# A change to a kernel

A Trainium2 kernel in Tile. Each change is traced through the code before it is run; then its result is given, and at the end why.

## The inputs

From the reference program:

~~~python
D_MODEL = 1024
BATCH = 1
SEQ = 2048
DEPTH = 1
CHUNK = 128
D_MIX = D_MODEL
GA_GROUPS = 4
GA_WIDTH = D_MIX // 4
GA_HEAD = GA_WIDTH // GA_GROUPS
MB_HEADS = 4
MB_WIDTH = 3 * D_MIX // 8
MB_HEAD = MB_WIDTH // MB_HEADS
MB_CONV = 4
SC_HEADS = 6
SC_WIDTH = D_MIX - GA_WIDTH - MB_WIDTH
SC_HEAD = SC_WIDTH // SC_HEADS
EPS = 1e-6
IN_SPLITS = (GA_WIDTH,) * 3 + (MB_WIDTH,) * 5 + (MB_HEADS,) * 2 + (SC_WIDTH,) * 4
D_IN = sum(IN_SPLITS)
kernel_name = "hybrid_gmlp_mlstm_stickbreaking_block"
_first_inputs = setup_inputs
_narrow_inputs = setup_inputs
~~~

## The kernel

This version passes the check below.

~~~python
from contextlib import ExitStack, contextmanager
import concourse.bass as bass
import concourse.tile as tile
from concourse import mybir
from concourse.masks import make_identity
from concourse._compat import with_exitstack
F32 = mybir.dt.float32
F32R = mybir.dt.float32r
BF16 = mybir.dt.bfloat16
AF = mybir.ActivationFunctionType
ALU = mybir.AluOpType
AX = mybir.AxisListType
PSUM = bass.MemoryType.PSUM
DRAM = bass.MemoryType.DRAM
P = 128
SEQ = 2048
NT = SEQ // P
D = 1024
KT = D // P
EPS = 1e-6
BLOCKS = [5, 5, 6]
WMAX = 392
STK = -30
T5 = 6
BB = 6
OFF = dict(au=0, av=256, az=512, bq=768, bk=1152, bv=1536, bo=1920, bz=2304, bi=2688,
           cq=2696, ck=3080, cv=3464, cz=3848)
@with_exitstack
def hybrid_block_kernel(ctx: ExitStack, tc: tile.TileContext, x, c, norm_g, w_ada, b_ada, w_in,
                        ga_v_norm, ga_ws, ga_bs, mb_conv_w, mb_conv_b, mb_b_i, mb_b_f, mb_h_norm,
                        sc_q_norm, sc_k_norm, w_out, out):
    nc = tc.nc
    NBMAX = max(BLOCKS)
    HIGH = [-300]
    const = ctx.enter_context(tc.tile_pool(name="const", bufs=1))
    dram = ctx.enter_context(tc.tile_pool(name="scratch", bufs=1, space=DRAM))
    qkT_d = dram.tile([768, SEQ], F32, name="qkT_d")
    vb_d = dram.tile([SEQ, 4 * 97], F32, name="vb_d")
    gate_d = dram.tile([SEQ, 768], F32, name="gate_d")
    y_d = dram.tile([SEQ, 640], F32, name="y_d")
    ga_d = dram.tile([1, D], F32, name="ga_d")
    yb_d = dram.tile([P, 384], F32, name="yb_d")
    c_d = dram.tile([96, 4 * 97], F32, name="c_d")
    m_d = dram.tile([1, 64 * P], F32, name="m_d")
    k_d = [dram.tile([P, 2, SEQ], F32, name=f"k_d{p}") for p in range(3)]
    v_d = [dram.tile([P, NT, 2, P], F32, name=f"v_d{p}") for p in range(3)]
    vl_d = dram.tile([3 * NT, P], F32, name="vl_d")
    ident = const.tile([P, P], F32, name="ident")
    make_identity(nc, ident)
    fold = const.tile([P, 64], F32, name="fold")
    nc.vector.tensor_tensor(fold, ident[:, 0:64], ident[:, 64:128], ALU.add)
    neghalf = const.tile([P, 16], F32, name="neghalf")
    nc.gpsimd.memset(neghalf, -0.5)
    ones_sq = const.tile([P, P], F32, name="ones_sq")
    nc.vector.memset(ones_sq, 1.0)
    ones_row = ones_sq[0:1, :]
    prm = const.tile([P, 36], F32, name="prm")
    wsT = const.tile([P, 4, P], F32, name="wsT")
    vn_bc = const.tile([P, 256], F32, name="vn_bc")
    hn_bc = const.tile([P, 384], F32, name="hn_bc")
    bif_bc = const.tile([P, 2, 4], F32, name="bif_bc")
    c_act = const.tile([P, KT], F32, name="c_act")
    hscale = const.tile([P, D], F32, name="hscale")
    hshift = const.tile([P, D], F32, name="hshift")
    halo = const.tile([P, 6, 3], F32, name="halo")
    nc.gpsimd.memset(halo, 0.0)
    gates = const.tile([P, 2, NT, 4], F32, name="gates")
    vt_end = const.tile([P, 3, P], F32, name="vt_end")
    gT = const.tile([P, 64], F32, name="gT")
    ex = const.tile([P, 3, 64], F32, name="ex")
    decay = const.tile([P, 64], F32, name="decay")
    R_CW, R_CB, R_BS, R_GQ, R_GK = 0, 24, 30, 34, 35
    ps_ctx = ExitStack()
    pj_ctx = ExitStack()
    pproj = pj_ctx.enter_context(tc.tile_pool(name="pproj", bufs=3, space=PSUM, side="right"))
    pz = ps_ctx.enter_context(tc.tile_pool(name="pz", bufs=2, space=PSUM))
    pat = ps_ctx.enter_context(tc.tile_pool(name="pat", bufs=2, space=PSUM))
    pav = ps_ctx.enter_context(tc.tile_pool(name="pav", bufs=1, space=PSUM))
    lw = ExitStack()
    stg_p = lw.enter_context(tc.tile_pool(name="stg", bufs=2))
    wr_p = lw.enter_context(tc.tile_pool(name="wr", bufs=13))
    rs = ExitStack()
    rp = rs.enter_context(tc.tile_pool(name="rp", bufs=1, side="right"))
    stk = rs.enter_context(tc.tile_pool(name="stk", bufs=2, side="right"))
    tmp = rs.enter_context(tc.tile_pool(name="tmp", bufs=2, side="right"))
    Qst = rp.tile([P, NBMAX, 2, 2, P], F32R, name="Qst")
    @contextmanager
    def prio(off):
        p0 = tc.cur_priority
        tc.cur_priority = p0 + off
        yield
        tc.cur_priority = p0 + (tc.cur_priority - p0 - off)
    def flat(t):
        return t.rearrange("p a t -> p (a t)")
    def t512(name):
        return flat(tmp.tile([P, 4, P], F32, tag="t512", bufs=T5, name=name))
    xtiles = {}
    def load_x(i, j, halves=None):
        if halves is None:
            if j % 4 < 2:
                xt = tmp.tile([P, D], F32, tag="xt", name=f"xt{i}")
            else:
                xt = stk.tile([P, D], F32, tag="aT", bufs=3, name=f"xt{i}")
            nc.sync.dma_start(xt, x[0, i * P:(i + 1) * P, :])
            xtiles[i] = [[xt], None]
        else:
            for hh in range(2):
                nc.sync.dma_start(halves[hh], x[0, i * P:(i + 1) * P, hh * 512:(hh + 1) * 512])
            xtiles[i] = [halves, None]
    def rms_x(i):
        parts = xtiles[i][0]
        ssq = tmp.tile([P, 2], F32, tag="ssq", bufs=6, name=f"ssq{i}")
        for n, xp in enumerate(parts):
            junk = tmp.tile([P, D], BF16, tag="t512", bufs=T5, name=f"junk{i}_{n}")
            nc.scalar.activation(junk[:, :xp.shape[1]], xp, AF.Square, accum_out=ssq[:, n:n + 1])
        s0 = ssq[:, 0:1]
        if len(parts) == 2:
            nc.gpsimd.tensor_tensor(s0, s0, ssq[:, 1:2], ALU.add)
        nc.gpsimd.tensor_scalar(s0, s0, 1.0 / D, EPS, ALU.mult, ALU.add)
        nc.gpsimd.tensor_tensor(s0, s0, neghalf[:, 0:1], ALU.pow)
        xtiles[i][1] = s0
    def x_cols(i, c0, c1):
        parts = xtiles[i][0]
        return parts[0][:, c0:c1] if len(parts) == 1 else parts[c0 // 512][:, c0 % 512:(c1 - 1) % 512 + 1]
    def mod_x(i, c0, c1, eng=None):
        xc = x_cols(i, c0, c1)
        nc.vector.scalar_tensor_tensor(xc, xc, xtiles[i][1], hscale[:, c0:c1], ALU.mult, ALU.mult)
        (eng or nc.gpsimd).tensor_tensor(xc, xc, hshift[:, c0:c1], ALU.add)
    def vg_halves(i):
        return [tmp.tile([P, 2 * NBMAX * 64], F32, tag=tag, bufs=1, name=f"x{i}{tag}")[:, 0:512] for tag in ("va", "gu")]
    def get_x(i, j):
        load_x(i, j % 2)
        rms_x(i)
        for hh in range(len(xtiles[i][0])):
            w = D // len(xtiles[i][0])
            mod_x(i, hh * w, (hh + 1) * w)
    ntag = [0]
    split = {}
    def load_w(src, segs, kp):
        st = stg_p.tile([P, 2, WMAX], F32, tag="st", name=f"st{ntag[0]}_{kp}")
        o = 0
        for c0, w in segs:
            nc.sync.dma_start(st[:, :, o:o + w],
                              src[kp * 256:(kp + 1) * 256, c0:c0 + w].rearrange("(a p) f -> p a f", p=P))
            o += w
        return st
    def weights(src, segs, kps=range(KT // 2), staged=None):
        W = sum(w for _, w in segs)
        tiles = []
        key = segs[0][0]
        made = split.setdefault(key, {})
        for kp in kps:
            if kp * 2 in made:
                for k in (2 * kp, 2 * kp + 1):
                    wt = wr_p.tile([P, 2, WMAX], F32R, tag="wr", name=f"wr{ntag[0]}_{k}")
                    nc.sync.dma_start(wt[:, :, :W].bitcast(F32), made[k])
                    tiles.append(wt)
                continue
            st = staged[kp] if staged else load_w(src, segs, kp)
            for a in range(2):
                wt = wr_p.tile([P, 2, WMAX], F32R, tag="wr", name=f"wr{ntag[0]}_{kp}_{a}")
                nc.scalar.copy(wt[:, 0, :W], st[:, a, :W])
                (nc.vector if a == 0 else nc.gpsimd).tensor_tensor(
                    wt[:, 1, :W], st[:, a, :W], wt[:, 0, :W].bitcast(F32), ALU.subtract)
                made[2 * kp + a] = dram.tile([P, 2, W], F32, name=f"w_d{key}_{2 * kp + a}")
                nc.sync.dma_start(made[2 * kp + a], wt[:, :, :W].bitcast(F32))
                tiles.append(wt)
        ntag[0] += 1
        return tiles
    def c_segs(p):
        segs = [(OFF["cq"] + p * P, P), (OFF["ck"] + p * P, P), (OFF["cv"] + p * P, P)]
        return segs + [(OFF["bi"], 8)] if p == 0 else segs
    ht_p = lw.enter_context(tc.tile_pool(name="ht", bufs=1))
    hT = ht_p.tile([P, 2, KT, NBMAX * P], F32R, name="hT")
    wad_buf = [big[:, hh * 4:hh * 4 + 4, :] for big in
               [rp.tile([P, 8, 512], F32, tag=f"kv{n}", name=f"wad{n}") for n in range(2)] for hh in range(2)]
    rows = tmp.tile([36, P], F32, tag="t512", bufs=T5, name="rows")
    crow = tmp.tile([8, P], F32, tag="t512", bufs=T5, name="crow")
    brow = [stk.tile([P, 512], F32, tag="bb", bufs=BB, name=f"brow{n}") for n in range(4)]
    for n in (2, 0, 3, 1):
        nc.gpsimd.memset(brow[n], 0.0)
    g_bc = [stk.tile([P, 512], F32, tag="bb", bufs=BB, name=f"g_bc{n}") for n in range(2)]
    def ada_load(half):
        for n, c0 in enumerate((1024 + 512 * half, 512 * half)):
            for hh in range(2):
                nc.sync.dma_start(wad_buf[2 * n + hh], w_ada[0, 512 * hh:512 * hh + 512, c0:c0 + 512]
                                  .rearrange("(k p) f -> p k f", p=P))
    def ada(half):
        cs = slice(half * 512, half * 512 + 512)
        for n, c0 in enumerate((1024 + 512 * half, 512 * half)):
            pa = flat(pat.tile([P, 4, P], F32, tag="at", name=f"pada{half}_{n}"))
            acc = brow[c0 // 512]
            w0, w1 = wad_buf[2 * n], wad_buf[2 * n + 1]
            for k in range(6):
                nc.vector.scalar_tensor_tensor(acc, (w0 if k < 4 else w1)[:, k % 4, :], c_act[:, k:k + 1], acc,
                                               ALU.mult, ALU.add)
            for k in (6, 7):
                nc.tensor.matmul(pa, lhsT=c_act[:, k:k + 1].to_broadcast([P, P]), rhs=w1[:, k % 4, :],
                                 start=k == 6, stop=False)
            nc.tensor.matmul(pa, lhsT=ones_sq, rhs=acc, start=False, stop=True)
            if n == 0:
                nc.vector.scalar_tensor_tensor(hscale[:, cs], pa, 1.0, g_bc[half], ALU.add, ALU.mult)
            else:
                nc.scalar.copy(hshift[:, cs], pa)
    nc.sync.dma_start(crow, c.rearrange("o (k p) -> (o k) p", p=P))
    for n in (2, 0, 3, 1):
        nc.sync.dma_start(brow[n][0:1, :], b_ada[:, n * 512:(n + 1) * 512])
    ada_load(0)
    for n in range(2):
        nc.sync.dma_start(g_bc[n], norm_g[:, n * 512:(n + 1) * 512].broadcast_to([P, 512]))
    nc.gpsimd.dma_start(rows[R_CW:R_CW + 24, :], mb_conv_w.rearrange("o t (m p) -> (o t m) p", p=P))
    nc.gpsimd.dma_start(rows[R_CB:R_CB + 6, :], mb_conv_b.rearrange("o (m p) -> (o m) p", p=P))
    nc.gpsimd.dma_start(rows[R_BS:R_BS + 4, :], ga_bs.rearrange("o g p -> (o g) p"))
    for r, gsrc in ((R_GQ, sc_q_norm), (R_GK, sc_k_norm)):
        for hh in range(2):
            nc.gpsimd.dma_start(rows[r:r + 1, hh * 64:(hh + 1) * 64], gsrc)
    pcr = pat.tile([P, 4, P], F32, tag="at", name="pcr")
    nc.tensor.transpose(pcr[:, 0, 0:8], crow, ident[0:8, 0:8])
    sg0 = tmp.tile([P, KT], F32, tag="sg", bufs=1, name="sg0")
    nc.scalar.activation(sg0, pcr[:, 0, 0:8], AF.Sigmoid)
    nc.vector.tensor_tensor(c_act, pcr[:, 0, 0:8], sg0, ALU.mult)
    NB0 = BLOCKS[0]
    staged = {}
    for j in range(NB0):
        halves = None
        if j == 4:
            halves = vg_halves(4)
        elif j == 5:
            halves = [t512(f"x5_{hh}") for hh in range(2)]
        load_x(j, j, halves)
        if j < 2:
            staged[j] = load_w(w_in[0], c_segs(0), j)
    ada(0)
    for j in range(NB0):
        rms_x(j)
        if j == 0:
            wt0 = weights(w_in[0], c_segs(0), range(0, 2), staged)
    ada_load(1)
    pr = pat.tile([P, 4, P], F32, tag="at", name="pr")
    nc.tensor.transpose(pr[:, 0, 0:36], rows, ident[0:36, 0:36])
    nc.vector.tensor_copy(prm, pr[:, 0, 0:36])
    nc.vector.tensor_scalar(prm[:, R_GQ:R_GQ + 1], prm[:, R_GQ:R_GQ + 1], 0.125, None, ALU.mult)
    for j in (2, 3):
        staged[j] = load_w(w_in[0], c_segs(0), j)
    def hT_half(i, j, hh):
        cols = slice(j * P, (j + 1) * P)
        ks = slice(hh * 4, hh * 4 + 4)
        pt = (pat.tile([P, 4, P], F32, tag="at", name=f"pt{i}_{hh}") if i < BLOCKS[0] else
              pproj.tile([P, 512], F32, tag="proj", name=f"pt{i}_{hh}").rearrange("p (k t) -> p k t", k=4))
        for k in range(4):
            kk = hh * 4 + k
            nc.tensor.transpose(pt[:, k, :], x_cols(i, kk * P, (kk + 1) * P), ident)
        nc.scalar.copy(hT[:, 0, ks, cols], pt)
        nc.vector.tensor_tensor(hT[:, 1, ks, cols], pt, hT[:, 0, ks, cols].bitcast(F32), ALU.subtract)
    def proj_tc(ps, wt, j, W, ks=range(KT)):
        cols = slice(j * P, (j + 1) * P)
        for k in ks:
            nc.tensor.matmul(ps, lhsT=hT[:, 0, k, cols], rhs=wt[k][:, 0, :W], start=k == 0, stop=False)
            nc.tensor.matmul(ps, lhsT=hT[:, 0, k, cols], rhs=wt[k][:, 1, :W], start=False, stop=False)
            nc.tensor.matmul(ps, lhsT=hT[:, 1, k, cols], rhs=wt[k][:, 0, :W], start=False, stop=k == KT - 1)
            yield 3 * W / 2.4
    def c_proj(b, t0, nb, p):
        segs = c_segs(p)
        W = sum(w for _, w in segs)
        if t0 > 0:
            T0 = t0 * P
            for s0 in range(0, T0, 512):
                s1 = min(s0 + 512, T0)
                nc.sync.dma_start(Kst[:, :, s0:s1].bitcast(F32), k_d[p][:, :, s0:s1])
                nc.sync.dma_start(Vst[:, s0 // P:s1 // P].bitcast(F32), v_d[p][:, s0 // P:s1 // P])
        with prio(HIGH[0]):
            wt = weights(w_in[0], segs)
        for j in range(nb):
            ps = pproj.tile([P, 512], F32, tag="proj", name=f"pc{p}_{t0 + j}")
            yield from proj_tc(ps[:, :W], wt, j, W)
            nxt = c_evac(b, t0, p, j, ps)
            next(nxt)
            if j > 0:
                run(prev)
            prev = nxt
        run(prev)
    late = []
    v_before = {}
    def values(pool_after, act_after):
        b, p, i, dv, vt = late.pop(0)
        with tc.issue_after(pool_after.ins):
            nc.gpsimd.tensor_tensor(dv, dv, vt, ALU.subtract)
        dv2 = dv.rearrange("p (h d) -> p h d", h=2)
        with tc.issue_after(act_after.ins):
            nc.scalar.copy(Vst[:, i, :, 0:64], dv2)
        nc.gpsimd.tensor_tensor(Vst[:, i, :, 64:128], dv2, Vst[:, i, :, 0:64].bitcast(F32), ALU.subtract)
        if b < len(BLOCKS) - 1:
            nc.sync.dma_start(v_d[p][:, i], Vst[:, i].bitcast(F32))
    def c_evac(b, t0, p, j, ps):
        i = t0 + j
        if p == 0:
            nc.vector.tensor_tensor(gates[:, :, i, :], ps[:, 384:392].rearrange("p (a h) -> p a h", a=2),
                                    bif_bc, ALU.add)
        sq = tmp.tile([P, 4, 64], F32, tag="sq", bufs=1, name=f"sq{p}_{i}")
        nc.scalar.activation(sq.rearrange("p a d -> p (a d)"), ps[:, 0:256], AF.Square)
        rr = tmp.tile([P, 4], F32, tag="rr", name=f"rr{p}_{i}")
        nc.vector.tensor_reduce(rr, sq, AX.X, ALU.add)
        nc.gpsimd.tensor_scalar(rr, rr, 1.0 / 64, EPS, ALU.mult, ALU.add)
        rr_pow = nc.gpsimd.tensor_tensor(rr, rr, neghalf[:, 0:4], ALU.pow)
        dv = tmp.tile([P, P], F32, tag="dv", bufs=4, name=f"dv{p}_{i}")
        if i == 0:
            nc.gpsimd.memset(dv[0:1, :], 0.0)
        else:
            nc.sync.dma_start(dv[0:1, :], v_before[p][P - 1:P, :])
        vt = vt_end[:, p, :] if j == BLOCKS[b] - 1 else tmp.tile([P, P], F32, tag="vt", bufs=4, name=f"vt{p}_{i}")
        v_copy = nc.scalar.copy(vt, ps[:, 256:384])
        nc.sync.dma_start(dv[1:P, :], vt[0:P - 1, :])
        nc.sync.dma_start(vl_d[p * NT + i:p * NT + i + 1, :], vt[P - 1:P, :])
        v_before[p] = vt
        late.append((b, p, i, dv, vt))
        if j >= 2:
            values(rr_pow, v_copy)
        qk = tmp.tile([P, 4, 2, 64], F32, tag="t512", bufs=T5, name=f"qk{p}_{i}")
        nc.vector.tensor_tensor(qk, ps[:, 0:256].rearrange("p (a d) -> p a d", a=4).unsqueeze(2)
                                .to_broadcast([P, 4, 2, 64]),
                                rr.unsqueeze(2).unsqueeze(3).to_broadcast([P, 4, 2, 64]), ALU.mult)
        yield
        pt = pat.tile([P, 4, P], F32, tag="at", name=f"pq{p}_{i}")
        for a in range(4):
            nc.tensor.transpose(pt[:, a, :], qk[:, a].rearrange("p r d -> p (r d)"), ident)
        ks = Kst[:, :, i * P:(i + 1) * P]
        gq, gk = prm[:, R_GQ:R_GQ + 1], prm[:, R_GK:R_GK + 1]
        nc.scalar.activation(ks, pt[:, 2:4, :], AF.Copy, scale=gk)
        nc.scalar.activation(Qst[:, j, 0], pt[:, 0:2, :], AF.Copy, scale=gq)
        nc.vector.scalar_tensor_tensor(ks[64:128], pt[64:128, 2:4, :], gk[64:128], ks[64:128].bitcast(F32),
                                       ALU.mult, ALU.subtract)
        nc.vector.scalar_tensor_tensor(Qst[:, j, 1], pt[:, 0:2, :], gq, Qst[:, j, 0].bitcast(F32),
                                       ALU.mult, ALU.subtract)
        if b < len(BLOCKS) - 1:
            nc.sync.dma_start(k_d[p][:, :, i * P:(i + 1) * P], ks.bitcast(F32))
    def stick(p, t0, nb):
        units = []
        for j in range(nb):
            for h in range(2):
                s1 = t0 + j + 1
                while s1 > 0:
                    s0 = (s1 - 1) // 4 * 4
                    units.append((t0 + j, j, h, s0, s1))
                    s1 = s0
        carry = {}
        acc = {}
        outs = {}
        st = {}
        vlast = {}
        front_act, front_pool = [None], [None]
        def front(u):
            i, j, h, s0, s1 = u
            w = (s1 - s0) * P
            nm = f"{p}_{i}_{h}_{s0}"
            z = pz.tile([P, 512], F32, tag="z", name=f"z{nm}")
            kk = Kst[:, h, s0 * P:s1 * P]
            nc.tensor.matmul(z[:, :w], lhsT=Qst[:, j, 0, h, :], rhs=kk, start=True, stop=False)
            nc.tensor.matmul(z[:, :w], lhsT=Qst[:, j, 1, h, :], rhs=kk, start=False, stop=True)
            bb = stk.tile([P, 512], F32, tag="bb", bufs=BB, name=f"bb{nm}")
            front_act[0] = nc.scalar.activation(bb[:, :w], z[:, :w], AF.Sigmoid, scale=-1.0)
            if s1 == i + 1:
                front_pool[0] = nc.gpsimd.affine_select(out=bb[:, w - P:w], in_=bb[:, w - P:w], pattern=[[-1, P]],
                                        compare_op=ALU.is_gt, fill=1.0, base=0, channel_multiplier=1)
                if h == 0:
                    vlast[i] = stk.tile([P, P], F32, tag="vlast", name=f"vlast{p}_{i}")
                    nc.sync.dma_start(vlast[i], vl_d[p * NT + i:p * NT + i + 1, :].broadcast_to([P, P]))
            rev = bb[:, 0:w][:, ::-1]
            nc.vector.tensor_tensor_scan(rev, rev, rev, carry.get((i, h), 1.0), ALU.mult, ALU.bypass)
            carry[i, h] = bb[:, 0:1]
            st[u] = [bb, None]
            return 2 * w / 2.4
        def middle(u):
            i, j, h, s0, s1 = u
            nm = f"{p}_{i}_{h}_{s0}"
            bb = st[u][0]
            nb_ = s1 - s0
            at = pat.tile([P, 4, P], F32, tag="at", name=f"at{nm}")
            for s in range(nb_):
                nc.tensor.transpose(at[:, s, :], bb[:, s * P:(s + 1) * P], ident)
            aT = stk.tile([P, 4, 2, P], F32R, tag="aT", bufs=3, name=f"aT{nm}")
            nc.scalar.copy(aT[:, :nb_, 0, :], at[:, :nb_, :])
            nc.vector.tensor_tensor(aT[:, :nb_, 1, :], at[:, :nb_, :], aT[:, :nb_, 0, :].bitcast(F32), ALU.subtract)
            st[u][1] = aT
            return nb_ * 109
        def back(u):
            i, j, h, s0, s1 = u
            aT = st.pop(u)[1]
            if s1 == i + 1:
                acc[i, h] = pav.tile([P, 4, P], F32, tag="av", name=f"av{p}_{i}_{h}")[:, 0:2, :]
            av = acc[i, h]
            nb_ = s1 - s0
            for s in range(nb_ - 1, -1, -1):
                nc.tensor.matmul(flat(av), lhsT=Vst[:, s0 + s, h, :], rhs=flat(aT[:, s]),
                                 start=(s0 + s == i), stop=(s0 + s == 0))
            if s0 == 0:
                t1 = stk.tile([P, P], F32, tag="avs", name=f"avs{p}_{i}_{h}")
                nc.scalar.copy(t1, av[:, 1, :])
                t2 = stk.tile([P, P], F32, tag="avt", name=f"avt{p}_{i}_{h}")
                nc.vector.tensor_tensor(t2, av[:, 0, :], t1, ALU.add)
                outs[i, h] = t2
            return nb_ * 109
        def fin(u):
            i, j, h, s0, s1 = u
            if s0 != 0 or h != 1:
                return 0
            py = flat(pat.tile([P, 4, P], F32, tag="at", name=f"py{p}_{i}"))
            for hh in range(2):
                nc.tensor.matmul(py[:, hh * 64:(hh + 1) * 64], lhsT=outs.pop((i, hh)), rhs=fold, start=True, stop=True)
            yc = stk.tile([P, P], F32, tag="yc", bufs=1, name=f"yc{p}_{i}")
            nc.vector.tensor_tensor(yc, py[:, 0:P], vlast.pop(i), ALU.add)
            nc.sync.dma_start(y_d[i * P:(i + 1) * P, 256 + p * P:256 + (p + 1) * P], yc)
            return 430
        N = len(units)
        for n in range(N + 3):
            for lag, fn in ((0, front), (1, middle), (2, back), (3, fin)):
                if 0 <= n - lag < N:
                    yield fn(units[n - lag])
            if late and n >= 2:
                values(front_pool[0], front_act[0])
    def stick_cost(t0, nb):
        return sum(2 * ((i + 1) * (2 * P / 2.4 + 218) + 215) for i in range(t0, t0 + nb))
    def bqk_proj(t0, nb, half):
        with prio(HIGH[0]):
            wt = weights(w_in[0], [(OFF["bq"] + half * 384, 384)])
        n = nb * P // 2
        for mm in range(3):
            m = half * 3 + mm
            for q in range(2):
                ps = pproj.tile([P, 512], F32, tag="proj", name=f"pb{m}_{t0}_{q}")
                mc = slice(mm * P, (mm + 1) * P)
                tcs = slice(q * n, (q + 1) * n)
                for k in range(KT):
                    nc.tensor.matmul(ps[:, :n], lhsT=wt[k][:, 0, mc], rhs=hT[:, 0, k, tcs], start=k == 0, stop=False)
                    nc.tensor.matmul(ps[:, :n], lhsT=wt[k][:, 0, mc], rhs=hT[:, 1, k, tcs], start=False, stop=False)
                    nc.tensor.matmul(ps[:, :n], lhsT=wt[k][:, 1, mc], rhs=hT[:, 0, k, tcs], start=False,
                                     stop=k == KT - 1)
                    yield 3 * n / 2.4
                xb = tmp.tile([P, 64 * NBMAX + 3], F32, tag="xb", name=f"xb{m}_{t0}_{q}")
                nc.gpsimd.tensor_copy(xb[:, 0:3], halo[:, m, :])
                nc.scalar.copy(xb[:, 3:3 + n], ps[:, :n])
                nc.gpsimd.tensor_copy(halo[:, m, :], xb[:, n:n + 3])
                acc = t512(f"acc{m}_{t0}_{q}")
                nc.scalar.activation(acc[:, :n], ps[:, :n], AF.Identity, scale=prm[:, R_CW + 18 + m:R_CW + 19 + m],
                                     bias=prm[:, R_CB + m:R_CB + m + 1])
                for tap in range(3):
                    cw = prm[:, R_CW + tap * 6 + m:R_CW + tap * 6 + m + 1]
                    nc.vector.scalar_tensor_tensor(acc[:, :n], xb[:, tap:tap + n], cw, acc[:, :n], ALU.mult, ALU.add)
                sg = t512(f"sgc{m}_{t0}_{q}")
                nc.scalar.activation(sg[:, :n], acc[:, :n], AF.Sigmoid)
                nc.vector.scalar_tensor_tensor(acc[:, :n], acc[:, :n], 1.0 if m < 3 else 96.0 ** -0.5, sg[:, :n],
                                               ALU.mult, ALU.mult)
                nc.sync.dma_start(qkT_d[m * P:(m + 1) * P, t0 * P + q * n:t0 * P + (q + 1) * n], acc[:, :n])
    def bv_proj(t0, nb):
        with prio(HIGH[0]):
            wt = weights(w_in[0], [(OFF["bv"], 384)])
        for j in range(nb):
            i = t0 + j
            ps = pproj.tile([P, 512], F32, tag="proj", name=f"pv{i}")
            yield from proj_tc(ps[:, :384], wt, j, 384)
            vb = t512(f"vb{i}")
            vv = vb[:, 0:388].rearrange("p (h e) -> p h e", h=4)
            nc.gpsimd.memset(vv[:, :, 96:97], 1.0)
            nc.scalar.copy(vv[:, :, 0:96], ps[:, :384].rearrange("p (h e) -> p h e", h=4))
            nc.sync.dma_start(vb_d[i * P:(i + 1) * P, :], vb[:, 0:388])
    def bg_proj(t0, nb, half):
        c0 = half * 192
        with prio(HIGH[0]):
            wt = weights(w_in[0], [(OFF["bo"] + c0, 192), (OFF["bz"] + c0, 192)])
        for j in range(nb):
            i = t0 + j
            ps = pproj.tile([P, 512], F32, tag="proj", name=f"pg{half}_{i}")
            yield from proj_tc(ps[:, :384], wt, j, 384)
            sg = t512(f"sgg{half}_{i}")
            nc.scalar.activation(sg[:, 0:384], ps[:, 0:384], AF.Sigmoid)
            g = t512(f"gg{half}_{i}")
            nc.vector.tensor_tensor(g[:, 0:192], ps[:, 192:384], sg[:, 192:384], ALU.mult)
            nc.gpsimd.tensor_tensor(sg[:, 0:192], sg[:, 0:192], hn_bc[:, c0:c0 + 192], ALU.mult)
            nc.gpsimd.tensor_tensor(g[:, 0:192], g[:, 0:192], sg[:, 0:192], ALU.mult)
            nc.sync.dma_start(gate_d[i * P:(i + 1) * P, c0:c0 + 192], g[:, 0:192])
    def cz_proj(t0, nb):
        with prio(HIGH[0]):
            wt = weights(w_in[0], [(OFF["cz"], 384)])
        for j in range(nb):
            i = t0 + j
            ps = pproj.tile([P, 512], F32, tag="proj", name=f"pcz{i}")
            yield from proj_tc(ps[:, :384], wt, j, 384)
            sg = t512(f"sgz{i}")
            nc.scalar.activation(sg[:, 0:384], ps[:, 0:384], AF.Sigmoid)
            nc.vector.tensor_tensor(sg[:, 0:384], ps[:, 0:384], sg[:, 0:384], ALU.mult)
            nc.sync.dma_start(gate_d[i * P:(i + 1) * P, 384:768], sg[:, 0:384])
    def a_proj(t0, nb, p):
        with prio(HIGH[0]):
            wt = weights(w_in[0], [(OFF["au"] + p * P, P), (OFF["av"] + p * P, P), (OFF["az"] + p * P, P)])
        va = tmp.tile([P, 2, NBMAX, 64], F32, tag="va", bufs=1, name=f"va{p}_{t0}")
        gu = tmp.tile([P, 2, NBMAX, 64], F32, tag="gu", bufs=1, name=f"gu{p}_{t0}")
        for j in range(nb):
            i = t0 + j
            ps = pproj.tile([P, 512], F32, tag="proj", name=f"pa{p}_{i}")
            yield from proj_tc(ps[:, :384], wt, j, 384)
            t1 = t512(f"ta{p}_{i}")
            t2 = t512(f"tb{p}_{i}")
            nc.scalar.activation(t1[:, 0:256], ps[:, 0:256], AF.Square)
            nc.vector.tensor_scalar(t1[:, 0:256], t1[:, 0:256], 0.044715, 1.0, ALU.mult, ALU.add)
            nc.vector.tensor_tensor(t1[:, 0:256], ps[:, 0:256], t1[:, 0:256], ALU.mult)
            nc.scalar.activation(t1[:, 0:256], t1[:, 0:256], AF.Sigmoid, scale=1.5957691216057308)
            nc.scalar.activation(t1[:, 256:384], ps[:, 256:384], AF.Sigmoid)
            nc.vector.tensor_tensor(t2[:, 0:384], ps[:, 0:384], t1[:, 0:384], ALU.mult)
            nc.gpsimd.tensor_tensor(gu[:, :, j, :], t2[:, 0:128].rearrange("p (g d) -> p g d", g=2),
                                    t2[:, 256:384].rearrange("p (g d) -> p g d", g=2), ALU.mult)
            nc.scalar.activation(t1[:, 0:128], t2[:, 128:256], AF.Square)
            rr = tmp.tile([P, 2], F32, tag="rra", name=f"rra{p}_{i}")
            nc.vector.tensor_reduce(rr, t1[:, 0:128].rearrange("p (g d) -> p g d", g=2), AX.X, ALU.add)
            nc.gpsimd.tensor_scalar(rr, rr, 1.0 / 64, EPS, ALU.mult, ALU.add)
            nc.gpsimd.tensor_tensor(rr, rr, neghalf[:, 0:2], ALU.pow)
            for g in range(2):
                nc.vector.scalar_tensor_tensor(va[:, g, j, :], t2[:, 128 + g * 64:192 + g * 64], rr[:, g:g + 1],
                                               vn_bc[:, p * P + g * 64:p * P + g * 64 + 64], ALU.mult, ALU.mult)
        for g in range(2):
            n = nb * 64
            psp = flat(pat.tile([P, 4, P], F32, tag="at", name=f"psp{p}_{t0}_{g}"))
            nc.tensor.matmul(psp[:, :n], lhsT=wsT[:, 2 * p + g, :], rhs=va[:, g, 0:nb, :].rearrange("p j d -> p (j d)"),
                             start=True, stop=True)
            bs = prm[:, R_BS + 2 * p + g:R_BS + 2 * p + g + 1]
            gg = gu[:, g, 0:nb, :].rearrange("p j d -> p (j d)")
            nc.vector.scalar_tensor_tensor(gg, psp[:, :n], bs, gg, ALU.add, ALU.mult)
            c0 = (2 * p + g) * 64
            nc.sync.dma_start(y_d[t0 * P:(t0 + nb) * P, c0:c0 + 64].rearrange("(j p) d -> p j d", p=P),
                              gu[:, g, 0:nb, :])
    def gating():
        big = tmp.tile([P, D], F32, tag="xt", name="g_all")
        slot = [0]
        def t_(tag, shape=None):
            if shape is not None:
                return tmp.tile(shape, F32, tag=tag, bufs=1, name=tag)
            slot[0] += 1
            return big[0:64, (slot[0] - 1) * P:slot[0] * P]
        pg = flat(pat.tile([P, 4, P], F32, tag="at", name="pgate"))
        nc.tensor.transpose(pg[0:64, 0:128], gates[:, 0].rearrange("p i h -> p (i h)"), ident)
        nc.tensor.transpose(pg[0:64, 128:256], gates[:, 1].rearrange("p i h -> p (i h)"), ident)
        iT, fT = t_("g_i"), t_("g_f")
        nc.vector.tensor_copy(iT, pg[0:64, 0:128])
        nc.vector.tensor_copy(fT, pg[0:64, 128:256])
        e, u, r = t_("g_e"), t_("g_u"), t_("g_r")
        nc.scalar.activation(e, fT, AF.Abs)
        nc.scalar.activation(e, e, AF.Exp, scale=-1.0)
        nc.vector.tensor_scalar(u, e, 1.0, None, ALU.add)
        nc.vector.tensor_scalar(r, u, -1.0, None, ALU.add)
        nc.vector.tensor_tensor(e, e, r, ALU.subtract)
        nc.vector.reciprocal(r, u)
        nc.vector.tensor_tensor(e, e, r, ALU.mult)
        nc.scalar.activation(u, u, AF.Ln)
        nc.vector.tensor_tensor(u, u, e, ALU.add)
        nc.vector.scalar_tensor_tensor(fT, fT, 0.0, u, ALU.min, ALU.subtract)
        bc_, g, cg = t_("g_b"), t_("g_g"), t_("g_c")
        nc.vector.tensor_tensor_scan(bc_, fT, fT, 0.0, ALU.add, ALU.bypass)
        nc.vector.tensor_tensor(g, iT, bc_, ALU.subtract)
        nc.vector.tensor_tensor_scan(cg, g, g, -3.0e38, ALU.max, ALU.bypass)
        yield 0
        pr2 = flat(pat.tile([P, 4, P], F32, tag="at", name="pgrow"))
        nc.tensor.transpose(pr2[0:1, 0:64], bc_[:, 127:128], ident[0:64, 0:64])
        nc.tensor.transpose(pr2[0:1, 64:128], cg[:, 127:128], ident[0:64, 0:64])
        row = t512("g_row")[0:1, 0:320].rearrange("p (a r) -> p a r", a=5)
        nc.vector.tensor_copy(row[:, 0:2, :].rearrange("p a r -> p (a r)"), pr2[0:1, 0:128])
        for h in range(4):
            nc.vector.tensor_tensor_scan(row[:, 2, h::4], row[:, 1, h::4], row[:, 0, h::4], 0.0, ALU.max, ALU.add)
        nc.vector.memset(row[:, 3, 0:4], 0.0)
        nc.vector.tensor_copy(row[:, 3, 4:64], row[:, 2, 0:60])
        nc.vector.tensor_tensor(row[:, 4, :], row[:, 3, :], row[:, 1, :], ALU.max)
        nc.vector.tensor_tensor(row[:, 2, :], row[:, 3, :], row[:, 4, :], ALU.subtract)
        nc.scalar.activation(row[:, 2, :], row[:, 2, :], AF.Exp)
        yield 0
        pc = flat(pat.tile([P, 4, P], F32, tag="at", name="pgcol"))
        nc.tensor.matmul(pc[0:64, 0:1], lhsT=row[:, 3, :], rhs=ones_row[:, 0:1], start=True, stop=True)
        nc.tensor.matmul(pc[0:64, 1:2], lhsT=row[:, 4, :], rhs=ones_row[:, 0:1], start=True, stop=True)
        nc.tensor.matmul(pc[:, 64:128], lhsT=ones_row, rhs=row[:, 2, :], start=True, stop=True)
        col = t_("g_col", [64, 2])
        nc.vector.tensor_copy(col, pc[0:64, 0:2])
        nc.vector.tensor_copy(decay, pc[:, 64:128])
        M, wi, fl, ws = cg, iT, fT, u
        nc.vector.tensor_scalar(M, cg, col[:, 0:1], None, ALU.max)
        nc.sync.dma_start(m_d.rearrange("o (r t) -> (o r) t", t=P), M)
        nc.vector.tensor_scalar(wi, M, col[:, 0:1], -1.0, ALU.subtract, ALU.mult)
        nc.vector.scalar_tensor_tensor(fl, bc_, -1.0, M, ALU.mult, ALU.subtract)
        nc.vector.tensor_scalar(ws, g, col[:, 1:2], None, ALU.subtract)
        yield 0
        pe = flat(pat.tile([P, 4, P], F32, tag="at", name="pgex"))
        for n, a in enumerate((g, wi, fl, ws)):
            nc.tensor.transpose(pe[:, n * 64:(n + 1) * 64], a, ident[0:64, 0:64])
        nc.vector.tensor_copy(gT, pe[:, 0:64])
        nc.scalar.activation(ex.rearrange("p a r -> p (a r)"), pe[:, 64:256], AF.Exp)
    def bc4(ap, n):
        return ap.unsqueeze(2).to_broadcast([ap.shape[0], 4, n])
    def intra_weights(i, wT):
        nc.sync.dma_start(wT.rearrange("p h t -> p (h t)"), m_d[:, i * 512:(i + 1) * 512].broadcast_to([P, 512]))
        nc.gpsimd.affine_select(out=wT, in_=wT, pattern=[[0, 4], [1, P]], compare_op=ALU.is_ge,
                                fill=1.0e30, base=0, channel_multiplier=-1)
        for h in range(4):
            nc.scalar.activation(wT[:, h, :], wT[:, h, :], AF.Exp, scale=-1.0, bias=gT[:, 4 * i + h:4 * i + h + 1])
    def scores(s, qk2, pT, wT):
        for h in range(4):
            nc.tensor.matmul(s[:, h, :], lhsT=qk2[:, 4 + h, :], rhs=qk2[:, h, :], start=True, stop=True)
        nc.vector.tensor_tensor(pT, s, wT, ALU.mult)
    def weighted_k(i, kps, qk2, kw):
        for h in range(4):
            nc.tensor.transpose(kps[:, h, 0:96], qk2[:, 4 + h, :], ident[0:96, 0:96])
        nc.vector.tensor_tensor(kw, kps[:, :, 0:96], bc4(ex[:, 2, 4 * i:4 * i + 4], 96), ALU.mult)
    def normed(i, nd, sm, hh, sq, ss, g, dst):
        nc.vector.scalar_tensor_tensor(sm, nd[:, :, 96], -1.0, ex[:, 1, 4 * i:4 * i + 4], ALU.mult, ALU.max)
        nc.vector.tensor_tensor(sm, sm, nd[:, :, 96], ALU.max)
        nc.vector.reciprocal(sm, sm)
        nc.vector.tensor_tensor(hh, nd[:, :, 0:96], bc4(sm, 96), ALU.mult)
        nc.scalar.activation(sq, hh, AF.Square)
        nc.vector.tensor_reduce(ss, sq, AX.X, ALU.add)
        nc.gpsimd.tensor_scalar(ss, ss, 1.0 / 96, EPS, ALU.mult, ALU.add)
        nc.gpsimd.tensor_tensor(ss, ss, neghalf[:, 0:4], ALU.pow)
        nc.vector.tensor_tensor(hh, hh, bc4(ss, 96), ALU.mult)
        nc.gpsimd.tensor_tensor(dst, hh.rearrange("p h e -> p (h e)"), g, ALU.mult)
    def first_chunk():
        big = [tmp.tile([P, D], F32, tag="xt", name=f"m0_{n}") for n in range(2)]
        vg = [tmp.tile([P, 2 * NBMAX * 64], F32, tag=tag, bufs=1, name=f"m0{tag}") for tag in ("va", "gu")]
        qk2 = big[0][0:96, :].rearrange("p (a t) -> p a t", a=8)
        wT = big[1][:, 0:512].rearrange("p (h t) -> p h t", h=4)
        pT = big[1][:, 512:1024].rearrange("p (h t) -> p h t", h=4)
        vb = vg[0][:, 0:388].rearrange("p (h e) -> p h e", h=4)
        kw = vg[1][:, 0:384].rearrange("p (h e) -> p h e", h=4)
        nc.sync.dma_start(qk2, qkT_d[:, 0:P].rearrange("(a d) t -> d a t", d=96))
        nc.sync.dma_start(vb.rearrange("p h e -> p (h e)"), vb_d[0:P, :])
        nc.sync.dma_start(vg[1][:, 384:768], gate_d[0:P, 0:384])
        intra_weights(0, wT)
        yield 0
        def at(name):
            return pat.tile([P, 4, P], F32, tag="at", name=name)
        scores(at("m0s"), qk2, pT, wT)
        yield 0
        weighted_k(0, at("m0k"), qk2, kw)
        yield 0
        nps = at("m0n")
        for h in range(4):
            nc.tensor.matmul(nps[:, h, 0:97], lhsT=pT[:, h, :], rhs=vb[:, h, :], start=True, stop=True)
        nd = t512("m0nd")[:, 0:388].rearrange("p (h e) -> p h e", h=4)
        nc.vector.tensor_copy(nd, nps[:, :, 0:97])
        yield 0
        cps = at("m0c")
        for h in range(4):
            nc.tensor.matmul(cps[0:96, h, 0:97], lhsT=kw[:, h, :], rhs=vb[:, h, :], start=True, stop=True)
        C0 = t512("m0C")[0:96, 0:388]
        nc.vector.tensor_copy(C0.rearrange("p (h e) -> p h e", h=4), cps[0:96, :, 0:97])
        nc.sync.dma_start(c_d, C0)
        yield 0
        hh = big[1][:, 0:384].rearrange("p (h e) -> p h e", h=4)
        sq = big[1][:, 512:896].rearrange("p (h e) -> p h e", h=4)
        sm = tmp.tile([P, 2, 4], F32, tag="m0sm", bufs=1, name="m0sm")
        yb = vg[0][:, 0:384]
        normed(0, nd, sm[:, 0, :], hh, sq, sm[:, 1, :], vg[1][:, 384:768], yb)
        nc.sync.dma_start(yb_d, yb)
    def gate_gemv():
        acc = tmp.tile([P, D], F32, tag="xt", name="gacc")
        for n in range(2):
            cs = slice(n * 512, (n + 1) * 512)
            for k in range(KT):
                st = stg_p.tile([P, 2, WMAX], F32, tag="st", name=f"stgate{n}_{k}").rearrange("p a f -> p (a f)")
                nc.sync.dma_start(st[:, 0:512], w_ada[0, k * P:(k + 1) * P, 2048 + n * 512:2560 + n * 512])
                if k == 0:
                    nc.vector.tensor_scalar(acc[:, cs], st[:, 0:512], c_act[:, 0:1], None, ALU.mult)
                else:
                    nc.vector.scalar_tensor_tensor(acc[:, cs], st[:, 0:512], c_act[:, k:k + 1], acc[:, cs],
                                                   ALU.mult, ALU.add)
                yield 0
            pg = pproj.tile([P, 512], F32, tag="proj", name=f"pgt{n}")
            nc.tensor.matmul(pg[0:1, :], lhsT=ones_sq[:, 0:1], rhs=acc[:, cs], start=True, stop=True)
            gr = t512(f"gate{n}")
            nc.sync.dma_start(gr[0:1, :], b_ada[:, 2048 + n * 512:2560 + n * 512])
            nc.vector.tensor_tensor(gr[0:1, :], pg[0:1, :], gr[0:1, :], ALU.add)
            nc.sync.dma_start(ga_d[:, cs], gr[0:1, :])
            yield 860
    def run(g):
        for _ in g:
            pass
    def chain(*gens):
        for g in gens:
            yield from g
    def mix(a, n, g):
        for m, c in enumerate(a):
            yield c
            if m % n == n - 1:
                yield next(g, 0)
        yield from g
    def interleave(main, main_cost, side, side_cost):
        done = 0.0
        used = 0.0
        while True:
            with prio(STK):
                c = next(main, None)
            if c is None:
                break
            done += c
            while side is not None and used < done / main_cost * side_cost:
                c2 = next(side, None)
                if c2 is None:
                    side = None
                    break
                used += c2
        if side is not None:
            run(side)
    W0 = sum(w for _, w in c_segs(0))
    ps0 = []
    def mod_half(j, hh):
        mod_x(j, hh * 512, hh * 512 + 512, nc.vector if j % 2 == 0 else None)
        hT_half(j, j, hh)
    mod_half(0, 0)
    for j in range(NB0):
        if j + 1 < NB0:
            mod_half(j + 1, 0)
        if j < 3:
            ps = pproj.tile([P, 512], F32, tag="proj", name=f"pc0_{j}")
        elif j < 5:
            ps = pz.tile([P, 512], F32, tag="z", name=f"pc0_{j}")
        else:
            ps = flat(pav.tile([P, 4, P], F32, tag="av", name=f"pc0_{j}"))
        ps0.append(ps)
        run(proj_tc(ps[:, :W0], wt0, j, W0, range(0, 4)))
    ada(1)
    wt0 += weights(w_in[0], c_segs(0), range(2, 4), staged)
    nc.sync.dma_start(vn_bc, ga_v_norm.rearrange("o g d -> o (g d)").broadcast_to([P, 256]))
    nc.sync.dma_start(hn_bc, mb_h_norm.rearrange("o g d -> o (g d)").broadcast_to([P, 384]))
    nc.sync.dma_start(bif_bc[:, 0, :], mb_b_i.broadcast_to([P, 4]))
    nc.sync.dma_start(bif_bc[:, 1, :], mb_b_f.broadcast_to([P, 4]))
    wsl = tmp.tile([P, 4, P], F32, tag="t512", bufs=T5, name="wsl")
    nc.sync.dma_start(wsl, ga_ws[0].rearrange("g t s -> t g s"))
    pw = pat.tile([P, 4, P], F32, tag="at", name="pw")
    for g in range(4):
        nc.tensor.transpose(pw[:, g, :], wsl[:, g, :], ident)
    nc.vector.tensor_copy(wsT, pw)
    nc.gpsimd.affine_select(out=wsT, in_=wsT, pattern=[[0, 4], [1, P]], compare_op=ALU.is_ge,
                            fill=0.0, base=0, channel_multiplier=-1)
    Kst = rp.tile([P, 2, SEQ], F32R, tag="kv0", name="Kst")
    Vst = rp.tile([P, NT, 2, P], F32R, tag="kv1", name="Vst")
    mod_half(0, 1)
    ev = []
    for j in range(NB0):
        if j + 1 < NB0:
            mod_half(j + 1, 1)
        run(proj_tc(ps0[j][:, :W0], wt0, j, W0, range(4, 8)))
        ev.append(c_evac(0, 0, 0, j, ps0[j]))
        next(ev[j])
        if j > 0:
            run(ev[j - 1])
    run(ev[-1])
    t0 = 0
    for b, nb in enumerate(BLOCKS):
        last = b == len(BLOCKS) - 1
        chunk = nb * KT * 3 * 384 / 2.4
        HIGH[0] = 0 if b == 0 else -4000
        fillers = [
            (chain(bqk_proj(t0, nb, 0), bqk_proj(t0, nb, 1), bg_proj(t0, nb, 0)), 3),
            (chain(bg_proj(t0, nb, 1), cz_proj(t0, nb), a_proj(t0, nb, 0)), 3),
            (a_proj(t0, nb, 1), 1),
        ]
        if b == 1:
            fillers[0] = (mix(fillers[0][0], 8, gate_gemv()), 3)
        if last:
            fillers[0] = (mix(fillers[0][0], 36, gating()), 3)
            fillers[1] = (mix(fillers[1][0], 14, first_chunk()), 3)
        for p in range(3):
            if p > 0:
                run(c_proj(b, t0, nb, p))
            if b == 0 and p == 0:
                HIGH[0] = -400
            if p == 2 and not last:
                get_x(t0 + nb, 0)
                get_x(t0 + nb + 1, 1)
            interleave(stick(p, t0, nb), stick_cost(t0, nb), fillers[p][0], fillers[p][1] * chunk)
        tail = bv_proj(t0, nb)
        if last:
            run(tail)
        else:
            t1, n1 = t0 + nb, BLOCKS[b + 1]
            for m, _ in enumerate(chain(tail, c_proj(b + 1, t1, n1, 0))):
                j = m // KT - 1
                if 0 <= j < n1 and m % KT in (1, 5):
                    if m % KT == 1 and j + 2 < n1:
                        get_x(t1 + j + 2, j + 2)
                    hT_half(t1 + j, j, m % KT // 4)
        t0 += nb
    rs.close()
    lw.close()
    ps_ctx.close()
    pj_ctx.close()
    ld = ctx.enter_context(tc.tile_pool(name="ld", bufs=2))
    wk = ctx.enter_context(tc.tile_pool(name="wk", bufs=2, side="right"))
    wo_p = ctx.enter_context(tc.tile_pool(name="wo", bufs=1, side="right"))
    psS = ctx.enter_context(tc.tile_pool(name="psS", bufs=1, space=PSUM, side="right"))
    psN = ctx.enter_context(tc.tile_pool(name="psN", bufs=1, space=PSUM, side="right"))
    psK = ctx.enter_context(tc.tile_pool(name="psK", bufs=1, space=PSUM, side="right"))
    wo = [wo_p.tile([P, 2, D], F32R, tag=f"wo{k}", name=f"wo{k}") for k in range(KT)]
    wst = [ld.tile([P, 2, D], F32, tag=f"wst{kp}", bufs=1, name=f"wst{kp}") for kp in range(KT // 2)]
    def split_wo(k, n):
        cs = slice(n * 512, (n + 1) * 512)
        src = wst[k // 2][:, k % 2, cs]
        nc.scalar.copy(wo[k][:, 0, cs], src)
        (nc.gpsimd if k % 2 else nc.vector).tensor_tensor(wo[k][:, 1, cs], src, wo[k][:, 0, cs].bitcast(F32),
                                                          ALU.subtract)
    nds = {}
    loaded = {}
    yTs = {}
    def load(i):
        rws = slice(i * P, (i + 1) * P)
        qk2 = vb = None
        if i > 0:
            qk2 = ld.tile([96, 8, P], F32, tag="qk2", name=f"qk2_{i}")
            nc.sync.dma_start(qk2, qkT_d[:, rws].rearrange("(a d) t -> d a t", d=96))
            vb = ld.tile([P, 4, 97], F32, tag="vb", name=f"vbl{i}")
            nc.sync.dma_start(vb.rearrange("p h e -> p (h e)"), vb_d[rws, :])
        gt = ld.tile([P, 768], F32, tag="gt", name=f"gt{i}")
        if i == 0:
            nc.sync.dma_start(gt[:, 384:768], gate_d[rws, 384:768])
        else:
            nc.sync.dma_start(gt, gate_d[rws, :])
        y = ld.tile([P, D], F32, tag="y", name=f"y{i}")
        nc.sync.dma_start(y[:, 0:256], y_d[rws, 0:256])
        if i == 0:
            nc.sync.dma_start(y[:, 256:640], yb_d)
        nc.sync.dma_start(y[:, 640:1024], y_d[rws, 256:640])
        xt = ld.tile([P, D], F32, tag="x", name=f"xo{i}")
        nc.sync.dma_start(xt, x[0, rws, :])
        loaded[i] = qk2, vb, gt, y, xt
    def mlstm(i):
        qk2, vb = loaded[i][0:2]
        Cp = CT[0]
        wT = wk.tile([P, 4, P], F32, tag="wT", name=f"wT{i}")
        intra_weights(i, wT)
        pT = wk.tile([P, 4, P], F32, tag="pT", bufs=1, name=f"pT{i}")
        scores(psS.tile([P, 4, P], F32, tag="s", name=f"s{i}"), qk2, pT, wT)
        yield
        if i < NT - 1:
            kw = wk.tile([P, 4, 96], F32, tag="kw", bufs=1, name=f"kw{i}")
            weighted_k(i, psK.tile([P, 4, P], F32, tag="k", name=f"k{i}"), qk2, kw)
            yield
        ips = psI.tile([P, 4, P], F32, tag="i", name=f"i{i}")
        for h in range(4):
            nc.tensor.matmul(ips[:, h, 0:97], lhsT=qk2[:, h, :], rhs=Cp[:, h, :], start=True, stop=True)
        nd = wk.tile([P, 4, 97], F32, tag="nd", name=f"nd{i}")
        nc.vector.tensor_tensor(nd, ips[:, :, 0:97], bc4(ex[:, 0, 4 * i:4 * i + 4], 97), ALU.mult)
        yield
        nps = psN.tile([P, 4, P], F32, tag="n", name=f"n{i}")
        for h in range(4):
            nc.tensor.matmul(nps[:, h, 0:97], lhsT=pT[:, h, :], rhs=vb[:, h, :], start=True, stop=True)
        nc.vector.tensor_tensor(nd, nps[:, :, 0:97], nd, ALU.add)
        nds[i] = nd
        if i < NT - 1:
            yield
            cps = psK.tile([P, 4, P], F32, tag="k", name=f"c{i}")
            for h in range(4):
                nc.tensor.matmul(cps[0:96, h, 0:97], lhsT=kw[:, h, :], rhs=vb[:, h, :], start=True, stop=True)
            Cn = wk.tile([96, 4, 97], F32, tag="C", name=f"C{i}")
            nc.gpsimd.tensor_tensor(Cn, Cp, bc4(decay[0:96, 4 * i:4 * i + 4], 97), ALU.mult)
            nc.vector.tensor_tensor(Cn, cps[0:96, :, 0:97], Cn, ALU.add)
            CT[0] = Cn
    def mixed(i):
        gt, y, xt = loaded[i][2:]
        nc.gpsimd.tensor_tensor(y[:, 640:1024], y[:, 640:1024], gt[:, 384:768], ALU.mult)
        if i > 0:
            hh = wkb.tile([P, 4, 96], F32, tag="hh", name=f"hh{i}")
            sq = wkb.tile([P, 4, 96], F32, tag="sq", name=f"sqo{i}")
            sm = wkb.tile([P, 2, 4], F32, tag="sm", name=f"sm{i}")
            normed(i, nds.pop(i), sm[:, 0, :], hh, sq, sm[:, 1, :], gt[:, 0:384], y[:, 256:640])
    def turned(i):
        y = loaded[i][3]
        yT = wkb.tile([P, 2, KT, P], F32R, tag="yT", name=f"yT{i}")
        yTs[i] = yT
        for hf in (0, 1):
            pt = psT.tile([P, 4, P], F32, tag="t", name=f"pty{i}_{hf}")
            for k in range(4):
                kk = hf * 4 + k
                nc.tensor.transpose(pt[:, k, :], y[:, kk * P:(kk + 1) * P], ident)
            nc.scalar.copy(yT[:, 0, hf * 4:hf * 4 + 4, :], pt)
            nc.vector.tensor_tensor(yT[:, 1, hf * 4:hf * 4 + 4, :], pt, yT[:, 0, hf * 4:hf * 4 + 4, :].bitcast(F32),
                                    ALU.subtract)
            yield
    def out_proj(i, ns=range(2)):
        yT, xt = yTs[i], loaded[i][4]
        for n in ns:
            cs = slice(n * 512, (n + 1) * 512)
            po = psO.tile([P, 512], F32, tag="o", name=f"po{i}_{n}")
            for k in range(KT):
                nc.tensor.matmul(po, lhsT=yT[:, 0, k, :], rhs=wo[k][:, 0, cs], start=k == 0, stop=False)
                nc.tensor.matmul(po, lhsT=yT[:, 0, k, :], rhs=wo[k][:, 1, cs], start=False, stop=False)
                nc.tensor.matmul(po, lhsT=yT[:, 1, k, :], rhs=wo[k][:, 0, cs], start=False, stop=k == KT - 1)
                if k == KT - 1:
                    o = wkb.tile([P, 512], F32, tag="o", name=f"o{i}_{n}")
                    parts = 1 if i < NT - 1 or n == 0 else 2
                    for q in range(parts):
                        w = 512 // parts
                        oc = slice(q * w, (q + 1) * w)
                        gc = slice(n * 512 + q * w, n * 512 + (q + 1) * w)
                        nc.vector.tensor_tensor(o[:, oc], po[:, oc], gate_bc[:, gc], ALU.mult)
                        (nc.gpsimd if i < NT - 1 else nc.vector).tensor_tensor(o[:, oc], o[:, oc], xt[:, gc], ALU.add)
                        nc.sync.dma_start(out[0, i * P:(i + 1) * P, gc], o[:, oc])
                yield
    def chunk_ahead(i):
        yield from mlstm(i)
        mixed(i)
        yield
        yield from turned(i)
    def weave(main, side, at):
        for m, _ in enumerate(main):
            if m in at:
                next(side, None)
        run(side)
    for kp in range(KT // 2):
        if kp == 1:
            load(0)
        nc.sync.dma_start(wst[kp], w_out[0, kp * 256:(kp + 1) * 256, :].rearrange("(a p) f -> p a f", p=P))
    load(1)
    C0 = wk.tile([96, 4, 97], F32, tag="C", name="C0")
    nc.sync.dma_start(C0.rearrange("p h e -> p (h e)"), c_d)
    CT = [C0]
    wkb = ctx.enter_context(tc.tile_pool(name="wkb", bufs=2, side="right"))
    psO = ctx.enter_context(tc.tile_pool(name="psO", bufs=2, space=PSUM))
    psT = ctx.enter_context(tc.tile_pool(name="psT", bufs=2, space=PSUM))
    psI = ctx.enter_context(tc.tile_pool(name="psI", bufs=1, space=PSUM))
    mixed(0)
    run(turned(0))
    for k in range(KT):
        split_wo(k, 0)
    gate_bc = wkb.tile([P, D], F32, tag="gate", bufs=1, name="gate_bc")
    nc.sync.dma_start(gate_bc, ga_d.broadcast_to([P, D]))
    run(out_proj(0, [0]))
    for k in range(KT):
        split_wo(k, 1)
    ahead = chunk_ahead(1)
    for _ in range(6):
        next(ahead)
    run(out_proj(0, [1]))
    run(ahead)
    for i in range(1, NT):
        if i + 1 < NT:
            load(i + 1)
            weave(out_proj(i), chunk_ahead(i + 1), (0, 2, 4, 6, 8, 10, 13, 15))
        else:
            run(out_proj(i))
_INS = ["x", "c", "norm_g", "w_ada", "b_ada", "w_in", "ga_v_norm", "ga_ws", "ga_bs", "mb_conv_w", "mb_conv_b",
        "mb_b_i", "mb_b_f", "mb_h_norm", "sc_q_norm", "sc_k_norm", "w_out"]
_OUTS = [((1, 2048, 1024), "float32")]
def kernel(**inputs):
    import numpy as _np
    import concourse.bacc as _bacc
    import concourse.tile as _tile
    from concourse import mybir as _mybir
    from concourse.bass_utils import run_bass_kernel_spmd as _run
    nc = _bacc.Bacc("TRN2", target_bir_lowering=False, num_devices=1, dynamic_dma_scratch_size=4096)
    arrays, args = {}, []
    for name in _INS:
        a = _np.ascontiguousarray(inputs[name])
        arrays[f"in_{name}_dram"] = a
        args.append(nc.dram_tensor(f"in_{name}_dram", a.shape, _mybir.dt.from_np(a.dtype), kind="ExternalInput").ap())
    for i, (shape, dtype) in enumerate(_OUTS):
        dt = _mybir.dt.from_np(_np.dtype(dtype))
        args.append(nc.dram_tensor(f"out_{i}_dram", shape, dt, kind="ExternalOutput").ap())
    with _tile.TileContext(nc, schedule_with_timeline_sim=True) as tc:
        hybrid_block_kernel(tc, *args)
    r = _run(nc, [arrays], core_ids=[0])
    return r.results[0]["out_0_dram"]
~~~

## The check

Each version is built for the chip and then run in the instruction-level simulator with its race detector on. The run must end, and the outputs must be finite and agree with the reference within bounds. A version can fail by a data race, a semaphore race, a deadlock, NaN or inf, wrong values, a read of memory that it has not written, or a refusal by the build. The simulator fills memory that was never written with NaN and refuses most reads of bytes that still belong to an earlier tile. Tile gives a tile its slot at its first write; tiles of one tag take their slots in the order in which the code first writes them, while other ready work may be reordered; a deadlock over slots is found when the kernel is built. The race detector takes semaphore waits and drains, with what follows from them, as order. Queue order serves between TensorE's matmuls and transposes, except in the row-tile case below; on another engine it does not order a compute instruction's write after an earlier compute instruction's read, whatever the distance. It also counts as data races, when nothing orders them, two engines on one PSUM bank and 32-partition quadrant, reads included; two matmuls from different row tiles of one tiling mode into one bank and quadrant; and two Pool instructions in which different Q7 cores both read or both write the same 16 partitions, the cores being counted from each operand's start partition. A wait on an engine's compute instruction covers its earlier compute instructions. Most reads of SBUF or PSUM bytes last written under another tensor's name are refused, padding included.

## Change 1, to the kernel above

~~~diff
--- before.py
+++ after.py
@@ -685,7 +685,7 @@
             if m % n == n - 1:
                 yield next(g, 0)
         yield from g
-    def interleave(main, main_cost, side, side_cost):
+    def interleave(main, main_cost, side, side_cost, more=False):
         done = 0.0
         used = 0.0
         while True:
@@ -700,7 +700,7 @@
                     side = None
                     break
                 used += c2
-        if side is not None:
+        if side is not None and not more:
             run(side)
     W0 = sum(w for _, w in c_segs(0))
     ps0 = []
@@ -759,8 +759,10 @@
         if b == 1:
             fillers[0] = (mix(fillers[0][0], 8, gate_gemv()), 3)
         if last:
-            fillers[0] = (mix(fillers[0][0], 36, gating()), 3)
-            fillers[1] = (mix(fillers[1][0], 14, first_chunk()), 3)
+            side = chain(mix(chain(bqk_proj(t0, nb, 0), bqk_proj(t0, nb, 1), bg_proj(t0, nb, 0)), 36, gating()),
+                         mix(chain(bg_proj(t0, nb, 1), cz_proj(t0, nb), a_proj(t0, nb, 0)), 14, first_chunk()),
+                         a_proj(t0, nb, 1), bv_proj(t0, nb))
+            fillers = [(side, 8 / 3)] * 3
         for p in range(3):
             if p > 0:
                 run(c_proj(b, t0, nb, p))
@@ -769,11 +771,9 @@
             if p == 2 and not last:
                 get_x(t0 + nb, 0)
                 get_x(t0 + nb + 1, 1)
-            interleave(stick(p, t0, nb), stick_cost(t0, nb), fillers[p][0], fillers[p][1] * chunk)
-        tail = bv_proj(t0, nb)
-        if last:
-            run(tail)
-        else:
+            interleave(stick(p, t0, nb), stick_cost(t0, nb), fillers[p][0], fillers[p][1] * chunk, last and p < 2)
+        if not last:
+            tail = bv_proj(t0, nb)
             t1, n1 = t0 + nb, BLOCKS[b + 1]
             for m, _ in enumerate(chain(tail, c_proj(b + 1, t1, n1, 0))):
                 j = m // KT - 1
~~~

### Trace

1. The hunks, in order.
 - `interleave` gains `more=False`. With `more` true, the closing `run(side)` is skipped, so a side generator can stay suspended.
 - In the last block, `side` becomes one chain: both `bqk_proj`, `bg_proj` 0 (mixed with `gating`), `bg_proj` 1, `cz_proj`, `a_proj` 0 (mixed with `first_chunk`), `a_proj` 1 and `bv_proj`. `fillers` holds the same generator three times, each with cost 8/3. Tags touched, among others: `wr` (13 slots), `proj` (3 PSUM slots), `t512` (T5 = 6), `va`/`gu` (1), `at` (2).
 - The `interleave` call passes `last and p < 2`. The last block's `run(tail)` goes, and `tail` is now made only for blocks that are not last.

2. Blocks 0 and 1. `more` is `last and p < 2`, which is False, so `run(side)` still ends each filler. `tail = bv_proj(t0, nb)` is still chained with the next `c_proj`. Nothing changes there.

3. Total work in the last block. `t0 = 10`, `nb = 6`, so `chunk = 6*8*3*384/2.4 = 23040`. One projection yields 48 times: 6 × 8 in the token-major ones, and 3 × 2 × 8 in `bqk_proj` with `n = 384`. Each yield is worth 480, so a projection is exactly one chunk. The chain has eight, or 384 yields of 480, plus zero-cost yields from the two mixes. Three shares of 8/3 make 8, so the budget is consistent. `bv_proj` is inside the chain, so `vb_d` rows 10..15 are still written before the last phase, because `more` is False at p = 2.

4. Where does the side stop at the end of p = 0? `stick` yields, for each (i, h), 2w/2.4 over widths summing to (i+1)·128, plus 109 twice per 128 columns. It also yields 430 per row i in `fin`. `stick_cost` is `2 * ((i + 1) * (2 * P / 2.4 + 218) + 215)`, the same sum. `done/main_cost` therefore ends at 1, and the side runs until `used` reaches 8/3·23040 = 61440. That is 128 costed yields; rounding could add one.
 - Yields 1–48 are `bqk_proj` half 0 and 49–96 are half 1.
 - Yields 97–128 are `bg_proj` half 0, 32 of its 48: j = 0, 1, 2, 3, all eight k each.
 - `gating` steps after yields 36, 72 and 108 cost 0 and do not move this point.
 So the generator is suspended inside `proj_tc` at j = 3, k = 7, its last matmul issued. The evacuation of `pg0_13` and all of j = 4 and j = 5 are not yet issued. One extra yield would only start j = 4.

5. What is still alive in `wr` at that point? `wt` of `bg_proj` 0 has eight tiles. Each `wt[k]` is read again at j = 4 and j = 5, since `proj_tc` reads `wt[k][:, 0, :W]` and `wt[k][:, 1, :W]` for every j. A tile is released only after all its accessors, so all eight remain held until the j = 5 matmuls. The `bqk_proj` tiles have all their readers issued and can be freed. That leaves at most 13 − 8 = 5 free slots.

6. What comes next in the code? `for p in range(3)` goes to p = 1 and does `run(c_proj(b, t0, nb, p))`. Its `weights` takes the `made` branch, since block 0 stored the split, and writes eight new tiles: `wt = wr_p.tile([P, 2, WMAX], F32R, tag="wr", ...)` followed by a DMA. Tiles 0..4 take the five free slots. Tile 5 needs a slot from `bg_proj` 0, and so do tiles 6 and 7: 16 live tiles against 13 slots. In the unchanged blocks the filler is drained by `run(side)` before this call, so every older `wr` tile has all its readers ahead of `c_proj` in the code.

7. Can the scheduler pull the j = 4 and j = 5 matmuls of `bg_proj` ahead and free those slots? Reordering of ready work is allowed, but the matmuls write new PSUM tiles: `ps = pproj.tile([P, 512], F32, tag="proj", name=f"pg{half}_{i}")`. Tag `proj` has three slots, and its tiles are first written in code order. The code now writes `pc1_10` .. `pc1_15` before `pg0_14` and `pg0_15`.
 - `pc1_10` can receive k = 0..4 only. Its k = 5 matmul reads `wt[5]`, which has no slot.
 - `pc1_10` is thus neither completed nor evacuated. The same holds for each later `pc1` tile that gets a slot.
 - `pg0_13` holds a third `proj` slot until its sigmoid and product have read it, so at most two `pc1` tiles fit at first.
 - Even with all three slots for `c_proj`, `pc1_13` would wait for one to be released, and `pg0_14` comes after `pc1_15`.

8. Could the pending evacuation of `pg0_13` break the loop? It writes `sg = t512(f"sgg{half}_{i}")`, whose tag comes after the six `qk1_*` tiles of `c_evac` in code order. Those need finished `pc1` accumulations. It is stuck behind the same tiles, and freeing it would still not yield `pg0_15`.

9. The cycle is closed: `c_proj` tile `wr` 5 waits for the release of a `bg_proj` weight tile, which waits for the matmuls of `pg0_15`. These wait for the first writes and releases of the `pc1` tiles, and the matmuls of `pc1_10` wait for `wr` 5. The priority offset in `with prio(HIGH[0])` changes urgency and not slot order within a tag, so it offers no exit. An escape would need the stop to fall in the last j or on a projection boundary; 128 − 96 = 32 is neither.

10. The stop at the end of p = 1: 256 costed yields = 144 (three projections) + 96 (`bg_proj` 1 and `cz_proj`) + 16. That is `a_proj` 0 after j = 1, with eight `wr` tiles still needed at j = 2..5. `c_proj` for p = 2 meets the same shortage again.

11. Remaining places. `first_chunk` steps every 14 yields of the second mix, so its six yields are over by yield 84, before `a_proj` 0 begins at 96; the one-slot `va` and `gu` are not contested. `gating` reads `gates`, complete after the p = 0 `c_proj` of the last block, which was issued in the previous block's tail. `gate_d` and `y_d` get the same writers as before.

12. Weighing: dataflow and totals hold, and no new unordered access appears. The slot shortage in `wr`, tied to the code order of `proj`, holds whatever the order of ready work. It concerns slots, so it is met when the kernel is built. Forecast: a deadlock at the p = 1 `c_proj` of the last block.

Verdict before the run: it deadlocks (chance of passing: 4 in 100).

### Result

The version deadlocked.

~~~text
DeadlockException: Deadlock detected!
Tile wr27_5_10422 (needed by I-10423, InstDMACopy from kernel.py::156) is waiting for a slot of tag 'wr' of pool 'wr' (bufs=13); all of that tag's slots are held by wr26_0_10051, wr26_1_10053, wr26_2_10055, wr26_3_10057, wr26_4_10059, wr26_5_10061, wr26_6_10063, wr26_7_10065, wr27_0_10412, wr27_1_10414, wr27_2_10416, wr27_3_10418, wr27_4_10420.
Tile m0_1_11100 (needed by I-11106, InstDMACopy from kernel.py::594) is waiting for a slot of tag 'xt' of pool 'tmp' (bufs=2); all of that tag's slots are held by g_all_9277, m0_0_11099.
Tile pc1_12_10515 (needed by I-10516, InstMatmult from kernel.py::258) is waiting for a slot of tag 'proj' of pool 'pproj' (bufs=3); all of that tag's slots are held by pc1_10_10428, pc1_11_10467, pg0_13_10337.
If the tiles on a line above must be live at the same time, raise bufs= for their tag or give some of them another tag.
  line 960, in kernel: with _tile.TileContext(nc, schedule_with_timeline_sim=True) as tc:
~~~

## Trying a fix

Step 9 found this fault: `wr27_5` is the sixth `c_proj` weight for p = 1; `wr26_0` to `wr26_7` belong to the suspended `bg_proj`, and `wr27_0` to `wr27_4` fill 13 slots. `pc1_12` confirms step 7. The repair must end fillers between projections, so 3, 3 and 2.

~~~diff
--- before.py
+++ after.py
@@ -686,5 +686,5 @@
                 yield next(g, 0)
         yield from g
-    def interleave(main, main_cost, side, side_cost, more=False):
+    def interleave(main, main_cost, side, side_cost):
         done = 0.0
         used = 0.0
@@ -701,5 +701,5 @@
                     break
                 used += c2
-        if side is not None and not more:
+        if side is not None:
             run(side)
     W0 = sum(w for _, w in c_segs(0))
@@ -760,8 +760,7 @@
             fillers[0] = (mix(fillers[0][0], 8, gate_gemv()), 3)
         if last:
-            side = chain(mix(chain(bqk_proj(t0, nb, 0), bqk_proj(t0, nb, 1), bg_proj(t0, nb, 0)), 36, gating()),
-                         mix(chain(bg_proj(t0, nb, 1), cz_proj(t0, nb), a_proj(t0, nb, 0)), 14, first_chunk()),
-                         a_proj(t0, nb, 1), bv_proj(t0, nb))
-            fillers = [(side, 8 / 3)] * 3
+            fillers[0] = (mix(fillers[0][0], 36, gating()), 3)
+            fillers[1] = (mix(fillers[1][0], 14, first_chunk()), 3)
+            fillers[2] = (chain(fillers[2][0], bv_proj(t0, nb)), 2)
         for p in range(3):
             if p > 0:
@@ -772,5 +771,5 @@
                 get_x(t0 + nb, 0)
                 get_x(t0 + nb + 1, 1)
-            interleave(stick(p, t0, nb), stick_cost(t0, nb), fillers[p][0], fillers[p][1] * chunk, last and p < 2)
+            interleave(stick(p, t0, nb), stick_cost(t0, nb), fillers[p][0], fillers[p][1] * chunk)
         if not last:
             tail = bv_proj(t0, nb)
~~~

Each filler is drained before the next `c_proj`, so no older weight or projection tile has a use behind it in the code. The change's aim of moving `bv_proj` under the last stick phase stays. The new overlap is only `bv_proj` with `stick` at p = 2; it takes eight `wr` tiles after `a_proj` has finished with its own, and no new tag or space. A pass is likely. Chance of passing: 92 in 100.

The patched version passed the check.

The run confirms that the patched version builds and passes the simulator; it was not run on a chip. The patch cures the fault: no filler is suspended at a `c_proj`, step 10's p = 2 stop included. It gives up the shared generator and the `8 / 3` shares, but keeps `bv_proj` beside `stick`. "must end fillers between projections, so 3, 3 and 2" overstates: whole shares of 2, 3 and 3 end there too.

## Why change 1 failed

The rule that decides the case comes from Tile's slot allocation: the tiles of one tag get their slots in code order, and a slot is free only after the last use of its tile. Code that runs while a generator is suspended is therefore ahead of the generator's remaining uses. Before the change, the unconditional `run(side)` put all of a filler's uses ahead of the next `c_proj`.

On a chip. The build stops while the instructions are being ordered, so no program exists and nothing reaches a chip.

The trace in hindsight. The forecast was right. Steps 4 to 7 decided it, and they hold.

One step is false. Step 11: "its six yields are over by yield 84". `first_chunk` has five yields and six segments; the sixth segment does run at yield 84, so the conclusion on `va` and `gu` stands.

Step 10's second shortage, at p = 2, was not run; the patched version lacks it, since every filler is drained there. Step 9's remark on where a stop would escape was not run either. The trace did not predict the `xt` line, which is likely a knock-on: the last part of `gating`, which reads `g_all`, runs only after costed yield 144, behind the blocked `c_proj`.

To carry over. When a change leaves a generator suspended across other code, count the slots its live tiles hold at the suspension point, and check whether its remaining instructions need slots of a tag that the code in between writes first.
